# A change to a kernel

A Trainium2 kernel in raw Bass. Each change is traced through the code before it is run; then its result is given, and at the end why.

## The inputs

From the reference program:

~~~python
D_MODEL = 2048
BATCH = 1
SEQ = 256
DEPTH = 2
CTX_LEN = 256
GRID_W = 64
Q_BLOCK = 128
ROPE_THETA = 10000.0
EPS = 1e-6
GQA_HEADS = 8
GQA_KV_HEADS = 2
GQA_GROUP = GQA_HEADS // GQA_KV_HEADS
GQA_HEAD_DIM = 128
GQA_WIDTH = GQA_HEADS * GQA_HEAD_DIM
MLA_HEADS = 8
MLA_NOPE_DIM = 128
MLA_ROPE_DIM = 64
MLA_QK_DIM = MLA_NOPE_DIM + MLA_ROPE_DIM
MLA_V_DIM = 128
MLA_Q_RANK = 512
MLA_KV_RANK = 512
MLA_WIDTH = MLA_HEADS * MLA_V_DIM
D_MIX = GQA_WIDTH + MLA_WIDTH
IN_SIZES = (GQA_WIDTH, GQA_KV_HEADS * GQA_HEAD_DIM, GQA_KV_HEADS * GQA_HEAD_DIM, GQA_WIDTH,
            MLA_Q_RANK, MLA_KV_RANK, MLA_ROPE_DIM, MLA_WIDTH)
D_IN = GQA_WIDTH + 2 * GQA_KV_HEADS * GQA_HEAD_DIM + GQA_WIDTH + MLA_Q_RANK + MLA_KV_RANK + MLA_ROPE_DIM + MLA_WIDTH
D_POOL = D_MODEL // 2
D_ATTN = D_MODEL // 2
D_MIX_2 = D_POOL + D_ATTN
POOL_WINDOWS = (2, 4, 8, 16)
N_POOL_GROUPS = len(POOL_WINDOWS)
POOL_GROUP = D_POOL // N_POOL_GROUPS
DIFF_HEAD_DIM = 64
ROPE_BASE = 10000.0
def setup_inputs(seed=0):
    out = dict(first_inputs(seed))
    for name, value in second_inputs(seed + 1).items():
        if name != "x":
            out[name + "_2"] = value
    return out
def setup_inputs(seed=0):
    import zlib
    import numpy as np
    out = dict(_drawn_inputs(seed))
    spreads = {}
    factors = {'ctx': 3.554,
     'b_ada': 8.0,
     'norm_g': 8.0,
     'q_gain': 8.0,
     'k_gain': 8.0,
     'cq_gain': 8.0,
     'ckv_gain': 8.0,
     'w_uq': 3.374,
     'norm_w_2': 3.827,
     'pool_scale_2': 5.988,
     'q_norm_w_2': 8.0,
     'k_norm_w_2': 8.0,
     'lambda_q1_2': 3.451,
     'lambda_k1_2': 8.0,
     'lambda_k2_2': 7.483,
     'subln_w_2': 35.187}
    for name, (base, spread) in spreads.items():
        noise = np.random.default_rng([zlib.crc32(name.encode()), seed]).standard_normal(out[name].shape)
        drawn = base * np.exp(spread * noise) if base else spread * noise
        out[name] = __import__('jax').numpy.asarray(drawn.astype(out[name].dtype))
    for name, factor in factors.items():
        out[name] = (out[name] * factor).astype(out[name].dtype)
    return out
~~~

## The kernel

This version passes the check below. Parts that the changes do not touch are left out, as marked.

~~~python
from contextlib import ExitStack
import numpy as np
import concourse.bass as bass
from concourse import mybir
P = 128
D = 2048
KC = D // P
S = 256
T = 2 * S
HEADS = 8
HD = 128
KV_HEADS = 2
# ... lines 13 to 15 left out
LAYERS = 4
# ... lines 17 to 29 left out
ADA_QUADS = LAYERS * ADA_BLOCKS
ADA_RING = 6
OPEN_UNITS = 4 * (ADA_FIRST + 1)
ADA_SPANS = ((0, 2),) + tuple((layer, part) for layer in range(1, LAYERS) for part in range(3))
# ... lines 34 to 42 left out
LAT = slice(S, T)
# ... lines 44 to 46 left out
def plan_phases():
    phases = []
    at = dict.fromkeys(("slot", "group", "fd", "fa", "tfull", "ada", "sq", "ms", "root", "apply", "head", "kroot",
                        "knorm", "att", "qk", "sub", "perm", "step", "xsq"), 0)
    def add(kind, **kw):
        ph = dict(kind=kind, at=dict(at), **kw)
        phases.append(ph)
        return ph
    def linear(name, layer, pairs, toks, mode, evac, dst, ada=0, sync=False, heads=None, att=None, sub=None,
               ahead=0, off=0, ranks=None):
        add("linear", name=name, layer=layer, pairs=pairs, toks=toks, mode=mode, evac=evac, dst=dst, ada=ada,
            sync=sync, heads=heads or {}, att=att, sub=sub, ahead=ahead, off=off, ranks=ranks)
        at["slot"] += 8 * pairs
        at["group"] += 2 * pairs
        at["ada"] += ada
        at["sq"] += sum(1 for h in range(2 * pairs) if squares(name, h))
        if evac in ("copy", "res"):
            at["fd"] += 2 * pairs
        else:
            at["fa"] += 2 * pairs
            at["tfull"] += 2 * pairs
        if evac == "res":
            at["xsq"] += 2 * pairs - 1
        if sub:
            at["sub"] += HEADS
    def attention(layer, comps, scale, slots, both, wide=False):
        spans = [(q0 + qt * P, nk) for q0, nk in ([(S, T), (0, S)] if both else [(S, T)]) for qt in range(S // P)]
# ... lines 74 to 77 left out
        a = dict(steps=steps, comps=comps, scale=scale, at0=at["att"], qk0=at["qk"], layer=layer, wide=wide)
        assert wide or len(steps) + 1 <= slots
        at["att"] += len(steps)
# ... lines 81 to 86 left out
    at["step"] += KC
    at["apply"] += KC
    at["ada"] += ADA_FIRST
    for layer in range(LAYERS):
        both = layer % 2 == 0
        toks = ALL if both else LAT
        if layer > 0:
            add("root", layer=layer)
            add("apply", layer=layer, name="ada")
            at["apply"] += KC
        q_heads = {7: ("q", 0, 0), 8: ("q", 1, 0), 9: ("q", 0, 1), 11: ("q", 1, 1), 12: ("q", 2, 0), 14: ("q", 2, 1)}
        if layer < 2:
            linear("q", layer, 2, toks, "feat", "copy", "Q", heads=q_heads, ahead=5, ada=2)
            linear("kv", layer, 1, ALL, "kv", "copy", "KV", ada=1, heads=all_stages({0: ("q", 3), 1: ("k", 0)}))
            att = attention(layer, 1, HD ** -0.5, 34, both)
            att["first"] = at["slot"]
            linear("cq", layer, 1, toks, "feat", "copy", "C", att=att, ada=1)
            linear("ckv", layer, 1, ALL, "feat", "copy", "C", att=att, off=2, ada=1)
            linear("g_mla", layer, 2, toks, "feat", "silu", "G", att=att, ada=2)
            add("kr", layer=layer, att=att)
# ... lines 107 to 116 left out
            for name, groups, t, turn in (("cq", [("QN", g, "feat") for g in range(4)]
# ... lines 118 to 121 left out
                add("short", name=name, layer=layer, toks=t, evac=groups, turn=turn,
# ... lines 123 to 129 left out
            add("attn", layer=layer, att=attention(layer, 1, (HD + 64) ** -0.5, 0, both, True), name="mla")
        else:
# ... lines 132 to 136 left out
            att = attention(layer, 2, 64 ** -0.5, 34, both)
            att["first"] = at["slot"]
            linear("pool_v", layer, 2, toks, "feat", "copy", "Q", ada=ada, att=att)
            add("mix", layer=layer, att=att)
# ... lines 141 to 143 left out
            linear("pool_g", layer, 2, toks, "feat", "gate", "Q", ada=ada, att=att)
            linear("attn_g", layer, 2, toks, "feat", "gate", "G", ada=ada, sync=True, sub=True)
        add("ysplit", layer=layer, toks=toks)
        linear("out", layer, 4, toks, "feat", "res", "X", ada=4 if layer < LAYERS - 1 else 0, ahead=3)
# ... lines 148 to 154 left out
def build(nc, dram, out):
    PH = plan_phases()
    SLOTS = PH[-1]["end"]["slot"]
    ctx = ExitStack()
    with ctx:
# ... lines 160 to 168 left out
        hh = place("h_high", [P, KC, T], F32R)
        hl = place("h_low", [P, KC, T], F32R)
# ... lines 171 to 175 left out
        xT = place("x_residual", [P, KC, T])
# ... lines 177 to 194 left out
        sc_in = place("cond", [P, KC, 4])
        sc32 = place("cond_silu", [P, KC, 32])
        adaT = place("ada", [P, LAYERS * ADA_ROWS, 4])
        adaB = place("ada_bias", [P, LAYERS * ADA_ROWS])
        mod_scale = place("mod_scale", [P, KC, 2])
# ... lines 200 to 203 left out
        ropeA = place("rope_heads", [P, 2, S])
        ropeB = place("rope_mla", [P, 2, S])
        pool_v = place("pool_values", [P, 2, PAD + S + PAD])
        pool_s = place("pool_sums", [P, 2, PAD + S + PAD])
# ... lines 208 to 211 left out
        stat = place("softmax_stats", [P, 8, 4])
        eps_col = place("eps", [P, 1])
# ... lines 214 to 222 left out
        def sem(name):
            return ctx.enter_context(nc.semaphore(name))
# ... lines 225 to 242 left out
        perm_done, roped = sem("perm_done"), sem("roped")
        turn_perm, turned = sem("turn_perm"), sem("turned")
        sc_done, max_done, exp_done, p_done = sem("sc_done"), sem("max_done"), sem("exp_done"), sem("p_done")
        tr_done, pt_done, o_done, o_read = sem("tr_done"), sem("pt_done"), sem("o_done"), sem("o_read")
        sub_sq, sub_sum, sub_root, sub_normed = sem("sub_sq"), sem("sub_sum"), sem("sub_root"), sem("sub_normed")
        y_high, y_low = sem("y_high"), sem("y_low")
        pooled, mix_done = sem("pooled"), sem("mix_done")
        cond_in, table_in = sem("cond_in"), sem("table_in")
        const_in, x_in, x_out, rope_in = sem("const_in"), sem("x_in"), sem("x_out"), sem("rope_in")
        cond_zero, cond_ready, lam_sum, lam_exp = sem("cond_zero"), sem("cond_ready"), sem("lam_sum"), sem("lam_exp")
        ends = {e: sem(f"phase_end_{e}") for e in ("pe", "act", "dve")}
        own_act, own_dve, own_pool = sem("own_act"), sem("own_dve"), sem("own_pool")
# ... lines 255 to 261 stand in the diff
        def handed_over(pi, eng):
            ph = PH[pi]
            if pi > 0 and (ph["kind"] in HANDED or ph.get("sync")):
                for s in ends.values():
                    eng.wait_ge(s, pi)
        def rounds(ph, body):
            for i in range(ph["pairs"]):
                body(i)
        def columns_ready(layer, parts):
            return ADA_FIRST if layer == 0 and parts == 2 else \
                ADA_FIRST + ADA_SPANS.index((layer, parts - 1)) + 1
        def span_of(quad):
            return (quad - ADA_FIRST) // 4, (quad - ADA_FIRST) % 4
        FREE = []
        na = nd = 2
        for ph in PH:
            n = {"linear": 2 * ph.get("pairs", 0), "short": len(ph.get("evac", ())), "kr": 1, "mix": 4}.get(
                ph["kind"], 0)
            for g in range(n):
                if ph["kind"] == "linear" and ph["evac"] not in ("copy", "res"):
# ... lines 282 to 288 left out
        for ph in PH:
            FD_AT[ph["at"]["slot"]] = ph["at"]["fd"]
            if ph["kind"] == "linear" and ph["evac"] == "copy":
                for g in range(2 * ph["pairs"]):
# ... lines 293 to 299 left out
        for ph in PH:
# ... lines 301 to 306 left out
        for e, layer in enumerate(sorted(v[0] for v in SWAPS.values())):
            SWAP_DMAS.append(SWAP_DMAS[-1] + (2 if layer < 2 else 8))
        PARTS, n_parts = [], 0
        for ph in PH:
            PARTS.append(n_parts)
            if ph["kind"] == "opening" or (ph["kind"] == "apply" and ph["name"] == "ada"):
                n_parts += KC
# ... lines 314 to 327 left out
        gained = pool_s[:, :, 0:S]
        swapped = pool_s[:, :, 0:S]
# ... lines 330 to 340 left out
        def split_beside(pi, t, split):
            beside = {5: {3: 1, 5: 2, 7: 3, 10: 4, 13: 5}, 3: {3: 1, 7: 2, 11: 3}}[PH[pi + 1]["ahead"]]
            if t in beside:
                split(PH[pi + 1]["at"]["slot"] + beside[t])
# ... lines 345 to 348 left out
        def group_end(ph, i, j):
            return max(k for k, (g, _) in enumerate(slot_plan(ph, i)) if g == j) + 1
# ... lines 351 to 355 left out
        def att_step(ph, slot):
            if not ph.get("att"):
                return None
            s = slot - ph["att"]["first"]
            return s if s <= len(ph["att"]["steps"]) else None
# ... lines 361 to 363 left out
        def _(sp):
            ws, was = dram["w_slots"], dram["ada_slots"]
            def slot(n):
                if n >= RAW:
                    sp.wait_ge(slot_used, n - RAW + 1)
                sp.dma_start(raw[:, n % RAW, :], ws[n, :, :]).then_inc(raw_landed[n % RAW], 16)
                if n in SWAPS:
                    swap(*SWAPS[n])
            def swap(layer, kind, j, e):
                sp.wait_ge(freed_dve, GROUP_FREED[e])
                if kind == "k":
                    sp.wait_ge(k_normed, KNORMS[e] + 1)
                if e > 0:
                    sp.wait_ge(roped, e)
                buf = {"q": (Q, G), "k": (kb, k2)}[kind][layer // 2]
                half = 64 if layer < 2 else 16
                for p in range(0, P, half):
                    sp.dma_start(swapped[p:p + half, :, :], buf[p ^ half:(p ^ half) + half, 2 * j:2 * j + 2, LAT]
                                 ).then_inc(perm_done, 16)
            def unit(u):
                place, landed, _ = unit_place(u)
                used = u + 1 - (ADA_RING if u < OPEN_UNITS else 2)
# ... lines 386 to 393 stand in the diff
                        if opens(ph, i):
                            sp.dma_start(sc_in[:, :, :], dram["cond"]).then_inc(cond_in, 16)
                            sp.dma_start(consts.ap(), dram["consts"]).then_inc(const_in, 16)
                            sp.dma_start(xT[:, :, :], dram["x0"]).then_inc(x_in, 16)
                            for c in range(4):
                                for half in range(2):
                                    for u in range(8 * c + 4 * half, 8 * c + 4 * half + 4):
                                        unit(u)
                                    if c > 0:
                                        slot(2 * c + half)
                                if c == 0:
                                    slot(0)
                                    slot(1)
                            for u in range(4 * ADA_FIRST, OPEN_UNITS):
                                unit(u)
# ... lines 409 to 414 stand in the diff
                                for q in range(4):
                                    if ADA_AFTER[q] == k:
                                        unit(u0 + 4 * i + q)
                    rounds(ph, round_)
                elif ph["kind"] in ("short", "kr", "mix"):
                    for k in range(len(ph["evac"]) if ph["kind"] == "short" else 2):
                        slot(at["slot"] + k)
        @block.gpsimd
        def _(pool):
            own_n = [0]
            def step(ins):
                ins.then_inc(own_pool, 1)
                own_n[0] += 1
# ... lines 428 to 430 left out
            for ph in PH:
# ... lines 432 to 435 left out
                for n_tile, t in enumerate((6, 7, 4, 5, 2, 3, 0, 1)):
# ... lines 437 to 439 left out
                    pool.wait_ge(freed_dve, 2 + ph["at"]["fd"] + n_tile // 2 + 1)
                    own()
                    step(nc.gpsimd.tensor_copy(pool_v[:, seg, PAD:PAD + S], v))
                    src, dst, width = pool_v, pool_s, 1
                    while width < w:
                        n = S + w - 2 * width
# ... lines 446 to 450 left out
                    step(nc.gpsimd.tensor_scalar(dst[:, seg, 0:S], src[:, seg, lo:lo + S], 1.0 / w, None, ALU.mult))
                    own()
                    for side, a in ((0, 0), (1, S - PAD)):
# ... lines 454 to 456 left out
                    nc.gpsimd.tensor_tensor(v, dst[:, seg, 0:S], v, ALU.subtract).then_inc(pooled, 1)
                    pool.wait_ge(pooled, 8 * (ph["layer"] - 2) + n_tile + 1)
                    nc.gpsimd.memset(pool_v[:, seg, PAD + S:], 0.0)
                    step(nc.gpsimd.memset(pool_v[:, seg, 0:PAD], 0.0))
        @block.scalar
        def _(act):
# ... lines 463 to 475 left out
            def mean_and_root(mean, root, src, inv):
                nc.scalar.activation(mean, src, ACT.Identity, scale=inv, bias=eps_col[:, 0:1])
                return nc.scalar.activation(root, src, ACT.Sqrt, scale=inv, bias=eps_col[:, 0:1])
# ... lines 479 to 498 left out
                        nc.scalar.activation(tmp[:, sq + t % 2, 0:w], raw_c[:, t, :], ACT.Square).then_inc(sq_done, 1)
                if k == 1:
                    act.wait_ge(ms_done, at["ms"] + RC)
                    mean_and_root(tmp[:, mean, 0:w], tmp[:, root, 0:w], sums[:, 0:w], 1.0 / RANK).then_inc(root_done, 1)
                if k == 3:
                    for t in range(RC):
                        act.wait_ge(scaled, at["apply"] + t + 1)
                        nc.scalar.copy(high_c[:, t, :], raw_c[:, t, :]).then_inc(part_high, 1)
            def shift_chunk(layer, t, done):
                r, c = layer * ADA_ROWS + t, 2 * (layer // 2)
                act.wait_ge(scaled, done)
                for st in range(2):
                    tk = slice(st * S, (st + 1) * S)
# ... lines 512 to 520 stand in the diff
                act.wait_ge(ends["dve"], 1)
                act.wait_ge(x_in, 16)
                for t in range(KC):
                    if t >= 5:
                        act.wait_ge(x_added, t - 4)
                    nc.scalar.activation(square_place(t), xT[:, t, :], ACT.Square).then_inc(sq_done, 1)
                x_root(0)
                act.wait_ge(const_in, N_CONST)
                row_copy(0, 4)
                high(0)
                high(1)
                row_copy(1, 8)
                for c in range(4):
# ... lines 534 to 543 left out
                evac(0, 0)
                evac(0, 1)
# ... lines 546 to 558 left out
            def att_copy(a, s, src, dst, old):
                nk = a["steps"][s][2]
                act.wait_ge(tr_done, a["at0"] + s + 1)
                if s >= old:
                    act.wait_ge(o_done, a["at0"] + s - old + 1)
                nc.scalar.copy(dst[:, 0:nk], src[:, 0:nk]).then_inc(pt_done, 1)
            def att_exp(a, s, ring, t0):
                h, q0, nk = a["steps"][s]
                comps = a["comps"]
                for c in range(s * comps, (s + 1) * comps):
# ... lines 569 to 573 left out
                    nc.scalar.activation(tmp[:, t0 + c % ring, 0:nk], src, ACT.Exp,
                                         scale=a["scale"] if a["wide"] else q_rs[:, k:k + 1],
                                         bias=stat[:, c % 8, 1:2],
                                         accum_out=stat[:, c % 8, 2:3]).then_inc(exp_done, 1)
            def att_side(ph, slot):
                s = att_step(ph, slot)
                if s is None:
                    return
                a = ph["att"]
                copy_first = a["comps"] == 2
                if s >= 1 and copy_first:
                    att_copy(a, s - 1, B, tmp[:, 4, :], 1)
                if s < len(a["steps"]):
                    att_exp(a, s, 2, 2)
                if s >= 1 and not copy_first:
                    att_copy(a, s - 1, B, tmp[:, 4, :], 1)
            def sub_side(ph, k):
# ... lines 591 to 598 left out
                if t == 0:
                    act.wait_ge(o_read, ph["at"]["att"])
# ... lines 601 to 603 left out
            act.dma_start(sel.ap(), dram["select"]).then_inc(const_in, 16)
            act.dma_start(adaB.ap(), dram["ada_bias"]).then_inc(const_in, 16)
            act.dma_start(cols.ap(), dram["cols"]).then_inc(const_in, 16)
            for place_in, name in ((lamv, "lambdas"), (ropeA.ap(), "rope_gqa"), (ropeB.ap(), "rope_mla"),
                                   (pool_edge.ap(), "pool_edge")):
                act.dma_start(place_in, dram[name]).then_inc(table_in, 16)
            for pi, ph in enumerate(PH):
                at, kind = ph["at"], ph["kind"]
                handed_over(pi, act)
                if kind == "start":
# ... lines 614 to 617 left out
                    for c in range(2):
                        nc.scalar.copy(stat[:, 7, c:c + 1], sc32[:, c, 0:1]).then_inc(freed_act, 1)
                elif kind == "root":
                    x_root(ph["layer"])
                elif kind == "apply" and ph["name"] == "ada":
                    layer = ph["layer"]
                    act.wait_ge(ada_ready, columns_ready(layer, 2))
                    for t in range(KC):
                        shift_chunk(layer, t, at["apply"] + t + 1)
                        split_beside(pi, t, high)
                    if layer == 2:
                        act.wait_ge(x_final, KC)
                        act.dma_start(dram["x_scratch"], xT[:, :, LAT]).then_inc(x_out, 16)
                elif kind == "linear":
                    n0, par0 = at["slot"], at["group"] % 2
                    n = ph["toks"].stop - ph["toks"].start
                    def evac(i, j):
# ... lines 635 to 638 left out
                        if ph["evac"] == "res" and ph["layer"] == 1:
# ... lines 640 to 642 left out
                            for t in range(2):
                                c = COL["final"] + 2 * g + t
                                if g < 2 * ph["pairs"] - 1:
                                    act.wait_ge(freed_dve, 2 + at["fd"] + g + 1)
                                else:
                                    act.wait_ge(x_tile, 2 * ph["layer"] + t + 1)
                                    if t == 0:
                                        nc.scalar.activation(tmp[:, 0, :], xT[:, 2 * g, :],
                                                             ACT.Square).then_inc(x_tile_sq, 1)
                                dst = gained[:, t, :] if g == 0 else tmp[:, 4, t * S:(t + 1) * S]
                                nc.scalar.activation(dst, xT[:, 2 * g + t, LAT], ACT.Square,
                                                     scale=cols[:, c:c + 1]).then_inc(x_gained, 1)
                            return
                        if ph["evac"] == "res" and ph["layer"] < LAYERS - 1 and 2 * i + j == 2 * ph["pairs"] - 1:
                            act.wait_ge(x_tile, 2 * ph["layer"] + 1)
                            nc.scalar.activation(tmp[:, 0, :], xT[:, 4 * i + 2, :], ACT.Square).then_inc(x_tile_sq, 1)
                            return
                        if ph["evac"] not in ("silu", "gate"):
                            return
                        act.wait_ge(slot_used, n0 + 8 * i + 4 * (j + 1))
                        act.wait_ge(t_free, at["tfull"] + 2 * i + j + 1)
                        nc.scalar.activation(tmp[:, 0:2, 0:n], M[:, 2 * half:2 * half + 2, 0:n],
                                             ACT.Silu).then_inc(freed_act, 1)
                    def round_(i):
                        if opens(ph, i):
# ... lines 668 to 673 stand in the diff
                                evac(i, 0)
                            head_side(ph, 8 * i + k)
                            att_side(ph, n0 + 8 * i + k)
                            sub_side(ph, 8 * i + k)
                            rank_side(ph, 8 * i + k)
                            if k == ADA_COLUMN and i < ph["ada"]:
                                span, part = span_of(at["ada"] + i)
                                if part == 3:
                                    row_copy(ADA_FIRST + span, 4 * (at["ada"] + i) + 4)
                        evac(i, 1)
                    rounds(ph, round_)
                elif kind in ("short", "kr", "mix"):
                    for k in range(len(ph["evac"]) if kind == "short" else 2):
                        high(at["slot"] + k + 1)
                        att_side(ph, at["slot"] + k)
                        rank_side(ph, k)
                elif kind == "attn":
                    a = ph["att"]
                    for s in range(0, len(a["steps"]) + 2, 2):
                        for d in (s, s + 1):
                            if d >= 2:
                                att_copy(a, d - 2, SC[:, d % 2, :], tmp[:, 4 + d % 2, :], 2)
                            if d < len(a["steps"]):
# ... lines 697 to 709 stand in the diff
                        split_beside(pi, t, high)
                    if layer == 1:
                        act.dma_start(ropeA[:, :, :], dram["rope_diff"]).then_inc(rope_in, 16)
                elif kind == "store":
                    layer = ph["layer"]
                    act.wait_ge(freed_dve, 2 + at["fd"])
                    act.dma_start(out if layer == LAYERS - 1 else dram["x_scratch"],
                                  xT[:, :, LAT]).then_inc(x_out, 16)
                if pi < len(PH) - 1:
                    nc.scalar.drain().then_inc(ends["act"], 1)
            act.wait_ge(x_out, 16 * LAYERS)
        @block.vector
        def _(dve):
# ... lines 723 to 743 left out
            def span_columns(span):
                dve.wait_ge(ada_col, ADA_FIRST + span + 1)
                layer, part = ADA_SPANS[span]
                r = layer * ADA_ROWS + part * KC
                src = AD[:, 0:64].rearrange("p (m b c) -> p b m c", m=4, b=4)
                dst = adaT[:, r:r + KC, :].rearrange("p (b m) c -> p b m c", m=4)
                bias = adaB[:, r:r + KC].rearrange("p (b m) -> p b m", m=4)
# ... lines 751 to 764 left out
            def rank_side(ph, k):
# ... lines 766 to 780 left out
                if k == 3:
                    for t in range(RC):
                        dve.wait_ge(part_high, PARTS[PH.index(ph)] + t + 1)
                        nc.vector.tensor_tensor(low_c[:, t, :], raw_c[:, t, :], high_c[:, t, :].bitcast(F32),
                                                ALU.subtract).then_inc(part_low, 1)
            def scales(layer, t0, t1):
                r, c, g = layer * ADA_ROWS + KC, 2 * (layer // 2), COL["norm_g"] + KC * layer
# ... lines 788 to 790 left out
            def scale_chunk(t):
                for st in range(2):
                    tk = slice(st * S, (st + 1) * S)
                    last = nc.vector.scalar_tensor_tensor(xs(t)[:, tk], xT[:, t, tk], mod_scale[:, t, st:st + 1],
# ... lines 795 to 811 left out
            def low_chunk(layer, t, done):
                r, c = layer * ADA_ROWS + t, 2 * (layer // 2)
                dve.wait_ge(part_high, done)
                for st in range(2):
                    tk = slice(st * S, (st + 1) * S)
# ... lines 817 to 833 left out
            def opening(evac):
                for t in range(1, KC):
# ... lines 836 to 865 left out
                evac(0, 0)
                evac(0, 1)
            def head_side(ph, k):
# ... lines 869 to 890 left out
                if s == (3 if kind == "k" else 2 if j == 3 else 1):
                    dve.wait_ge(perm_done, 16 * SWAP_DMAS[e + 1])
                    x = buf[:, 2 * j:2 * j + 2, LAT]
# ... lines 894 to 899 left out
            def rotate(x, other, scratch, table, tiles):
                cos = table[:, 0:1, :].to_broadcast([P, tiles, S])
                sin = table[:, 1:2, :].to_broadcast([P, tiles, S])
# ... lines 903 to 906 left out
            def att_max(a, s, ring):
                h, q0, nk = a["steps"][s]
                comps = a["comps"]
                c0 = s * comps
                for c in range(c0, c0 + comps):
                    dve.wait_ge(sc_done, a["qk0"] + c + 1)
                    src = (M if a["wide"] else SC)[:, c % ring, 0:nk]
                    step(nc.vector.reduce_max(stat[:, c % 8, 0:1], src, AX.X))
                    own()
                    if a["wide"]:
                        last = nc.vector.tensor_scalar(stat[:, c % 8, 1:2], stat[:, c % 8, 0:1], -a["scale"], None,
                                                       ALU.mult)
                    else:
                        k = scale_col(a, h, q0, c - c0)
                        last = nc.vector.tensor_scalar(stat[:, c % 8, 1:2], stat[:, c % 8, 0:1],
                                                       q_rs[:, k:k + 1], -1.0, ALU.mult, ALU.mult)
                    last.then_inc(max_done, 1)
            def att_weights(a, s, ring, t0):
                nk = a["steps"][s][2]
                comps = a["comps"]
                c0 = s * comps
                dve.wait_ge(exp_done, a["qk0"] + c0 + comps)
                for c in range(c0, c0 + comps):
                    step(nc.vector.reciprocal(stat[:, c % 8, 3:4], stat[:, c % 8, 2:3]))
                own()
                p0, r0 = tmp[:, t0 + c0 % ring, 0:nk], stat[:, c0 % 8, 3:4]
                if comps == 1:
                    nc.vector.tensor_scalar(p0, p0, r0, None, ALU.mult).then_inc(p_done, 1)
                else:
                    l, r1 = a["layer"] - 2, stat[:, (c0 + 1) % 8, 3:4]
                    step(nc.vector.tensor_tensor(r1, r1, lam[:, l:l + 1], ALU.mult))
                    step(nc.vector.tensor_scalar(p0, p0, r0, None, ALU.mult))
                    own()
                    nc.vector.scalar_tensor_tensor(p0, tmp[:, t0 + (c0 + 1) % ring, 0:nk], r1, p0,
                                                   ALU.mult, ALU.add).then_inc(p_done, 1)
            def att_output(a, s, o):
                h, q0, _ = a["steps"][s]
                dve.wait_ge(o_done, a["at0"] + s + 1)
                if a["wide"]:
                    g = G[:, h, q0:q0 + P]
                    nc.vector.tensor_tensor(g, o, g, ALU.mult).then_inc(o_read, 1)
# ... lines 948 to 954 stand in the diff
                a = ph["att"]
# ... lines 956 to 964 stand in the diff
                    return
                t, toks = k // 2, ph["toks"]
                w = toks.stop - toks.start
                dve.wait_ge(sub_root, ph["at"]["sub"] + t + 1)
                step(inverse_root(tmp[:, 2, 0:w], tmp[:, 3, 0:w]))
                own()
                c = COL["subln"] + ph["layer"] - 2
                g = G[:, t, toks]
                nc.vector.scalar_tensor_tensor(g, g, cols[:, c:c + 1], tmp[:, 2, 0:w], ALU.mult,
                                               ALU.mult).then_inc(sub_normed, 1)
            for pi, ph in enumerate(PH):
                at, kind = ph["at"], ph["kind"]
                handed_over(pi, dve)
                if kind == "start":
                    step(nc.vector.memset(eps_col[:, :], EPS))
                    for c in range(2):
                        nc.vector.memset(stat[:, 4, c:c + 1], 0.0).then_inc(freed_dve, 1)
                    nc.vector.memset(stat[:, 5, 0:1], 0.0).then_inc(t_free, 1)
                    nc.vector.memset(sc32[:, :, :], 0.0).then_inc(cond_zero, 1)
                elif kind == "root":
                    layer = ph["layer"]
                    dve.wait_ge(ada_ready, columns_ready(layer, 2))
                    scales(layer, 0, KC)
                    if layer == 2:
                        own()
                        g = COL["final"]
                        step(nc.vector.tensor_tensor(mod_scale[:, :, 1], mod_scale[:, :, 1], cols[:, g:g + KC],
                                                     ALU.mult))
                    x_root(layer)
                elif kind == "apply":
# ... lines 995 to 997 left out
                    for t in range(KC):
                        scale_chunk(t)
                        dve.wait_ge(scaled, at["apply"] + t + 1)
                        if t >= 1:
                            low_chunk(layer, t - 1, PARTS[pi] + t)
                        split_beside(pi, t, low)
                    low_chunk(layer, KC - 1, PARTS[pi] + KC)
                    if layer == 2:
                        for t in range(KC):
                            x, c = xT[:, t, LAT], COL["final"] + t
                            nc.vector.scalar_tensor_tensor(x, x, cols[:, c:c + 1], SC[:, 0, LAT], ALU.mult,
                                                           ALU.mult).then_inc(x_final, 1)
                elif kind == "linear":
# ... lines 1011 to 1013 left out
                    if ph["evac"] == "res":
                        dve.wait_ge(x_in, X_IN[layer])
                        dve.wait_ge(ada_ready, columns_ready(layer, 3))
                    if ph["name"] in ("kv", "k") and layer > 0:
                        dve.wait_ge(x_out, 16 * layer)
                    def evac(i, j):
# ... lines 1020 to 1023 left out
                        if ph["evac"] == "copy":
# ... lines 1025 to 1044 left out
                        elif ph["evac"] == "res":
                            dve.wait_ge(slot_used, complete)
                            xg = xT[:, :, :].rearrange("p (g t) n -> p g t n", t=2)
                            gate = adaT[:, :, :].rearrange("p (g t) c -> p g t c", t=2)
                            base = (layer * ADA_ROWS + 2 * KC) // 2
                            for t in range(2):
                                for st in ((0, 1) if n == T else (1,)):
                                    c = 2 * (layer // 2) + st
                                    x = xg[:, g, t, st * S:(st + 1) * S]
                                    last = nc.vector.scalar_tensor_tensor(
                                        x, ps[:, t, (st * S if n == T else 0):(st * S if n == T else 0) + S],
                                        gate[:, g + base, t, c:c + 1], x, ALU.mult, ALU.add)
                                if g == 2 * ph["pairs"] - 1 and layer < LAYERS - 1:
                                    last = last.then_inc(x_tile, 1)
                                    if t == 1:
                                        dve.wait_ge(x_tile, 2 * layer + 2)
                                        last = nc.vector.tensor_tensor(tmp[:, 1, :], xT[:, 2 * g + 1, :],
                                                                       xT[:, 2 * g + 1, :], ALU.mult)
                            last.then_inc(freed_dve, 1)
                            if layer < LAYERS - 1 and g < 2 * ph["pairs"] - 1:
# ... lines 1065 to 1076 left out
                            if layer == 1 and g < 2 * ph["pairs"] - 1:
# ... lines 1078 to 1084 left out
                        else:
# ... lines 1086 to 1091 left out
                            if ph["evac"] == "silu":
# ... lines 1093 to 1095 left out
                    def round_(i):
                        if opens(ph, i):
                            opening(evac)
                            return
                        for k in range(8):
                            if 8 * i + k >= ph["ahead"]:
                                low(n0 + 8 * i + k + 1)
                            if k == evac_slot(ph, i):
                                evac(i, 0)
                            head_side(ph, 8 * i + k)
                            att_side(ph, n0 + 8 * i + k)
# ... lines 1107 to 1110 left out
                        evac(i, 1)
                    rounds(ph, round_)
                elif kind == "short":
                    toks, layer = ph["toks"], ph["layer"]
                    n = toks.stop - toks.start
                    for k, (name, g, mode) in enumerate(ph["evac"]):
                        low(at["slot"] + k + 1)
                        rank_side(ph, k)
                        if 1 <= k <= len(ph["turn"]):
                            turn, j = ph["turn"][k - 1]
                            x = (krb if turn == "KR" else qr)[:, j:j + 1, LAT]
# ... lines 1122 to 1124 left out
                            rotate(x, B[:, None, 0:S], tmp[:, 2:3, 0:S], ropeB, 1).then_inc(turned, 1)
# ... lines 1126 to 1131 left out
                        else:
                            buf = {"QN": qn, "QR": qr, "KN": kn}[name]
                            dst, ps = buf[:, 2 * g:2 * g + 2, toks], ps[:, :, 0:n]
                        nc.vector.tensor_copy(dst, ps).then_inc(freed_dve, 1)
                elif kind == "kr":
                    for k in range(2):
                        low(at["slot"] + k + 1)
                        att_side(ph, at["slot"] + k)
                    half = at["group"] % 2
                    dve.wait_ge(slot_used, at["slot"] + 2)
                    nc.vector.tensor_copy(krb[:, 0, :], M[:, 2 * half, :]).then_inc(freed_dve, 1)
                elif kind == "mix":
                    toks = ALL if ph["layer"] % 2 == 0 else LAT
# ... lines 1145 to 1151 stand in the diff
                            dve.wait_ge(mix_done, 4 * (ph["layer"] - 2) + m + 1)
                            for t in range(2):
                                c = COL["pool_scale"] + 8 * (ph["layer"] - 2) + 2 * pg + t
# ... lines 1155 to 1161 stand in the diff
                    for s in range(0, len(a["steps"]) + 4, 2):
                        if s < len(a["steps"]):
                            att_max(a, s, 4)
                            att_max(a, s + 1, 4)
                            att_weights(a, s, 4, 0)
                            att_weights(a, s + 1, 4, 0)
                        for d in (s - 3, s - 2):
                            if 0 <= d < len(a["steps"]):
                                att_output(a, d, outs[d % 2][:, 0:P])
                elif kind == "ysplit":
                    for t in range(2 * HEADS):
                        src = (Q if t < HEADS else G)[:, t % HEADS, ph["toks"]]
                        dve.wait_ge(y_high, 2 * HEADS * ph["layer"] + t + 1)
                        nc.vector.tensor_tensor(hl[:, t, ph["toks"]], src, hh[:, t, ph["toks"]].bitcast(F32),
                                                ALU.subtract).then_inc(y_low, 1)
                        split_beside(pi, t, low)
                if pi < len(PH) - 1:
                    nc.vector.drain().then_inc(ends["dve"], 1)
        @block.tensor
        def _(pe):
            def three(o, pairs, first, last, skip=False):
                for q, (a, b) in enumerate(pairs):
# ... lines 1184 to 1220 left out
            def x_broadcast(layer):
# ... lines 1222 to 1225 left out
                if layer == 2:
                    for tt in range(2):
                        ins = nc.tensor.matmul(SC[:, 0, S + tt * P:S + (tt + 1) * P],
# ... lines 1229 to 1250 left out
            def span_unit(u):
                span, part = span_of(u // 4)
                k = 4 * part + u % 4
# ... lines 1254 to 1257 left out
                for j in range(4):
                    ins = nc.tensor.matmul(AD[32 * j:32 * j + 32, :], sc32[:, k, :],
                                           place[:, j * 512:(j + 1) * 512], start=k == 0, stop=k == KC - 1)
# ... lines 1261 to 1329 left out
            def att_values(a, s, pt, o):
# ... lines 1331 to 1336 left out
                ins.then_inc(o_done, 1)
            def att_side(ph, slot, pos):
                s = att_step(ph, slot)
                if s is None:
                    return
                a = ph["att"]
                if pos == 1 and s >= 1:
                    if s >= 2:
                        pe.wait_ge(o_read, a["at0"] + s - 1)
                    att_transpose(a, s - 1, tmp[:, 2 + ((s - 1) * a["comps"]) % 2, :], B)
                if pos == (1 if s == 0 else 0) and s < len(a["steps"]):
                    if s == 0:
                        pe.wait_ge(roped, HEADS_DONE[a["layer"]])
                        pe.wait_ge(freed_dve, 2 + FD_AT[a["first"]])
                        pe.wait_ge(k_rooted, KROOTS_DONE[a["layer"]])
                    att_scores(a, s, 2)
                if pos == 3 and s >= 1:
                    att_values(a, s - 1, tmp[:, 4, :], B[:, 0:P])
# ... lines 1355 to 1360 left out
            for pi, ph in enumerate(PH):
                at, kind = ph["at"], ph["kind"]
                handed_over(pi, pe)
                if kind == "start":
                    pe.wait_ge(cond_ready, 1)
                elif kind == "linear":
                    n0, g0, u0, toks = at["slot"], at["group"], 4 * at["ada"], ph["toks"]
                    w = toks.stop - toks.start
                    def opening_part(h):
# ... lines 1370 to 1378 left out
                        ins = feature_chunk(k, j, kk, KS, hh[:, c, toks], hl[:, c, toks], w, c == 0, c == KC - 1)
                        if kk == KS - 1:
                            ins.then_inc(slot_used, 1)
                    def opening():
                        for u in range(8):
                            ada_unit(u)
                            if u == 3:
                                pe.wait_ge(x_added, KC - 1)
# ... lines 1387 to 1408 left out
                    def round_(i):
# ... lines 1410 to 1413 left out
                        for k, (j, s) in enumerate(slot_plan(ph, i)):
# ... lines 1415 to 1419 left out
                            for kk in range(KS):
                                c = KS * s + kk
                                first, last = c == 0, c == KC - 1
                                if slot_plan(ph, i) is PAIRED and j == 0:
                                    if ph["name"] == "out":
                                        pe.wait_ge(y_low, KC * ph["layer"] + c + 1)
                                    else:
                                        pe.wait_ge(part_low, PARTS[pi - 1] + c + 1)
# ... lines 1428 to 1434 left out
                                att_side(ph, n, kk)
# ... lines 1436 to 1445 left out
                    if ph["evac"] == "res" and ph["layer"] < LAYERS - 1:
                        layer, g = ph["layer"], 2 * ph["pairs"] - 1
# ... lines 1448 to 1456 left out
                        if layer == 1:
                            pe.wait_ge(x_gained, 2 * g + 2)
                            for t in range(2):
                                token_sums(tmp[:, 4, t * S:(t + 1) * S], 4, False)
# ... lines 1461 to 1464 left out
                elif kind == "short":
                    toks = ph["toks"]
                    w = toks.stop - toks.start
                    rh, rl = rank_places(PH[pi - 1])[2:4]
                    for k, (_, _, mode) in enumerate(ph["evac"]):
# ... lines 1470 to 1472 left out
                        for kk in range(KS):
                            if k == 0:
                                pe.wait_ge(part_low, PARTS[pi - 1] + kk + 1)
# ... lines 1476 to 1482 left out
                        if k < len(ph["turn"]):
# ... lines 1484 to 1488 left out
                            nc.tensor.matmul(B[:, 0:S], PERM_MLA, (krb if name == "KR" else qr)[:, j, LAT],
                                             start=True, stop=True).then_inc(turn_perm, 1)
                elif kind == "kr":
                    half = at["group"] % 2
                    free_half(at["group"])
                    for k in range(2):
                        n = at["slot"] + k
                        pe.wait_ge(low_done, n + 1)
                        for kk in range(8):
                            c = 8 * k + kk
                            ins = feature_chunk(n, half, kk, 8, hh[:, c, :], hl[:, c, :], T, c == 0, c == KC - 1,
# ... lines 1500 to 1502 left out
                            if kk % 2:
                                att_side(ph, n, kk // 2)
                elif kind == "mix":
                    toks = ALL if ph["layer"] % 2 == 0 else LAT
                    w = toks.stop - toks.start
                    for k in range(2):
                        n = at["slot"] + k
                        att_side(ph, n, 0)
                        pe.wait_ge(low_done, n + 1)
                        wr = raw[:, n % RAW, :].rearrange("p (e k f) -> p e k f", e=2, k=2)
                        for e in range(2):
# ... lines 1514 to 1525 left out
                            att_side(ph, n, (1, 3)[e])
                elif kind == "attn":
                    a = ph["att"]
# ... lines 1529 to 1541 left out
                if pi < len(PH) - 1:
                    nc.tensor.drain().then_inc(ends["pe"], 1)
COL_SIZES = dict(q_gain=2, k_gain=2, cq=2 * RC, ckv=2 * RC, norm_g=4 * KC, final=KC, pool_scale=16, q_norm=2,
# ... lines 1545 to 1549 left out
def tables():
# ... lines 1551 to 1558 left out
    row = np.repeat(np.arange(S // GRID_W, dtype=f), GRID_W)
    col = np.tile(np.arange(GRID_W, dtype=f), S // GRID_W)
# ... lines 1561 to 1574 left out
    for g, w in enumerate(WINDOWS):
# ... lines 1576 to 1595 left out
    for layer in range(2):
# ... lines 1597 to 1609 left out
    for layer in range(2):
# ... lines 1611 to 1622 left out
def layout(i):
    def tiles(x):
        return np.ascontiguousarray(x.reshape(-1, KC, P).transpose(2, 1, 0))
    ada = np.stack([i["w_ada"][0], i["w_ada"][1], i["w_ada_2"][0], i["w_ada_2"][1]])
    first = ada[0].reshape(4, 4, P, ADA_BLOCKS, 512).transpose(3, 0, 2, 1, 4)[list(ADA_ORDER[:ADA_FIRST])]
    spans = ada.reshape(LAYERS, KC, P, 3, ADA_UNIT).transpose(0, 3, 1, 2, 4)
    spans = [spans[layer, part].reshape(-1, P, ADA_UNIT) for layer, part in ADA_SPANS]
# ... lines 1630 to 1636 left out
    a = dict(
        w_slots=weight_slots(i),
        ada_slots=ada,
        x0=tiles(np.concatenate([i["ctx"][0], i["x"][0]])),
        ctx2=tiles(i["ctx_2"][0]),
        cond=cond.reshape(4, KC, P).transpose(2, 1, 0),
# ... lines 1643 to 1647 left out
def kernel(**inputs):
# ... lines 1649 to 1652 left out
    dram = {k: nc.dram_tensor(k, v.shape, F32, kind="ExternalInput").ap() for k, v in arrays.items()}
    dram["x_scratch"] = nc.dram_tensor("x_scratch", (P, KC, S), F32, kind="Internal").ap()
    out = nc.dram_tensor("out", (P, KC, S), F32, kind="ExternalOutput").ap()
    build(nc, dram, out)
    r = run_bass_kernel_spmd(nc, [arrays], core_ids=[0])
    return np.ascontiguousarray(r.results[0]["out"].transpose(2, 1, 0)).reshape(1, S, D)
~~~

## The check

Each version is built for the chip and then run in the instruction-level simulator with its race detector on. The run must end, and the outputs must be finite and agree with the reference within bounds. A version can fail by a data race, a semaphore race, a deadlock, NaN or inf, wrong values, a read of memory that it has not written, or a refusal by the build. The simulator fills memory that was never written with NaN and refuses most reads of bytes that still belong to an earlier tile.

## Change 1, to the kernel above

~~~diff
--- before.py
+++ after.py
@@ -255,7 +255,8 @@
         block = ctx.enter_context(nc.Block())
         N_CONST = 16 * 4
         N_TABLES = 16 * 4
-        X_IN = {0: 32, 1: 64, 2: 96, 3: 112}
+        X_IN = {0: 64, 1: 160, 2: 192, 3: 208}
+        KR_CHUNK = 12
         ADA_AFTER = (1, 1, 5, 5)
         ADA_COLUMN = 6
         HANDED = ("start", "attn", "ysplit")
@@ -386,8 +387,22 @@
                 if used > 0:
                     sp.wait_ge(ada_used, used)
                 sp.dma_start(place, was[u, :, :]).then_inc(landed, 16)
-            for ph in PH:
+            def x_again(layer, c0, c1):
+                if layer == 0:
+                    sp.dma_start(xT[:, c0:c1, :], dram["x0"][:, c0:c1, :]).then_inc(x_in, 16)
+                    return
+                sp.dma_start(xT[:, c0:c1, LAT], dram["x_scratch"][:, c0:c1, :]).then_inc(x_in, 16)
+                if layer < 3:
+                    sp.dma_start(xT[:, c0:c1, 0:S], dram["ctx2"][:, c0:c1, :]).then_inc(x_in, 16)
+            for pi, ph in enumerate(PH):
                 at = ph["at"]
+                if ph["kind"] == "attn":
+                    for s in ends.values():
+                        sp.wait_ge(s, pi)
+                    if ph["layer"] > 0:
+                        sp.wait_ge(x_out, 16 * ph["layer"])
+                    x_again(ph["layer"], 0, KR_CHUNK)
+                    x_again(ph["layer"], KR_CHUNK + 1, KC)
                 if ph["kind"] == "linear":
                     n0, u0 = at["slot"], 4 * at["ada"]
                     def round_(i):
@@ -409,6 +424,14 @@
                             return
                         for k in range(8):
                             slot(n0 + 8 * i + k)
+                            if ph["name"] == "out" and ph["layer"] < 2 and (i, k) == (0, 3):
+                                for s in ends.values():
+                                    sp.wait_ge(s, pi - 1)
+                                x_again(ph["layer"], KR_CHUNK, KR_CHUNK + 1)
+                            if ph["name"] == "attn_g" and (i, k) == (0, 5):
+                                sp.wait_ge(o_done, at["att"])
+                                sp.wait_ge(x_out, 16 * ph["layer"])
+                                x_again(ph["layer"], 0, KC)
                             if ph["name"] == "out" and ph["layer"] < 2 and i == 0 and k == 0:
                                 sp.wait_ge(slot_used, n0)
                             if i < ph["ada"] and k in ADA_AFTER:
@@ -512,9 +535,12 @@
                     last = nc.scalar.activation(hh[:, t, tk], xs(t)[:, tk], ACT.Identity,
                                                 bias=adaT[:, r, c + st:c + st + 1])
                 last.then_inc(part_high, 1)
+            def root_table():
+                nc.scalar.activation(stat[:, 7, 3:4], eps_col[:, 0:1], ACT.Sqrt)
             def x_root(layer):
                 n = 6 if layer == 2 else 4
-                nc.scalar.activation(stat[:, 7, 3:4], eps_col[:, 0:1], ACT.Sqrt)
+                if layer == 0:
+                    root_table()
                 act.wait_ge(x_var, layer + 1)
                 nc.scalar.activation(x_rs[:, 0:n], x_ms[:, 0:n], ACT.Sqrt).then_inc(x_rooted, 1)
             def opening(evac):
@@ -668,6 +694,8 @@
                             opening(evac)
                             return
                         for k in range(8):
+                            if ph["evac"] == "res" and ph["layer"] < LAYERS - 1 and (i, k) == (ph["pairs"] - 1, 6):
+                                root_table()
                             if 8 * i + k >= ph["ahead"]:
                                 high(n0 + 8 * i + k + 1)
                             if k == evac_slot(ph, i):
@@ -697,13 +725,6 @@
                                 att_exp(a, d, 4, 0)
                 elif kind == "ysplit":
                     layer = ph["layer"]
-                    if layer == 0:
-                        act.dma_start(xT[:, :, :], dram["x0"]).then_inc(x_in, 16)
-                    else:
-                        act.wait_ge(x_out, 16 * layer)
-                        act.dma_start(xT[:, :, LAT], dram["x_scratch"]).then_inc(x_in, 16)
-                        if layer < 3:
-                            act.dma_start(xT[:, :, 0:S], dram["ctx2"]).then_inc(x_in, 16)
                     for t in range(2 * HEADS):
                         src = (Q if t < HEADS else G)[:, t % HEADS, ph["toks"]]
                         nc.scalar.copy(hh[:, t, ph["toks"]], src).then_inc(y_high, 1)
@@ -948,7 +969,7 @@
                 else:
                     dst = (Q if a["comps"] == 1 else G)[:, h, q0:q0 + P]
                     nc.vector.tensor_copy(dst, o).then_inc(o_read, 1)
-            def att_side(ph, slot):
+            def att_side(ph, slot, part=None):
                 s = att_step(ph, slot)
                 if s is None:
                     return
@@ -956,9 +977,11 @@
                 if s < len(a["steps"]):
                     if s == 0:
                         dve.wait_ge(q_scaled, a["layer"] + 1)
-                    att_max(a, s, 2)
-                    att_weights(a, s, 2, 2)
-                if s >= 1:
+                    if part in (None, "max"):
+                        att_max(a, s, 2)
+                    if part in (None, "weights"):
+                        att_weights(a, s, 2, 2)
+                if s >= 1 and part in (None, "output"):
                     att_output(a, s - 1, B[:, 0:P])
             def sub_side(ph, k):
                 if not ph["sub"] or k % 2 == 0:
@@ -1145,7 +1168,10 @@
                     n = toks.stop - toks.start
                     for k in range(2):
                         low(at["slot"] + k + 1)
+                        att_side(ph, at["slot"] + k, "max")
                         for e in range(2):
+                            if e == 1:
+                                att_side(ph, at["slot"] + k, "weights")
                             m = 2 * k + e
                             pg = 3 - m
                             half = (at["group"] + m) % 2
@@ -1155,7 +1181,7 @@
                                 last = nc.vector.tensor_scalar(Q[:, 2 * pg + t, toks], M[:, 2 * half + t, 0:n],
                                                                cols[:, c:c + 1], None, ALU.mult)
                             last.then_inc(freed_dve, 1)
-                        att_side(ph, at["slot"] + k)
+                        att_side(ph, at["slot"] + k, "output")
                 elif kind == "attn":
                     a = ph["att"]
                     outs = (B, AD)
~~~

### Trace

1. The hunks in order.
 - `X_IN` becomes 64, 160, 192, 208. `KR_CHUNK = 12` is new.
 - SP gains `x_again`, which loads parts of `xT` and raises `x_in`. In `attn` phases SP waits for all three `ends` to reach `pi`, then loads chunks 0..11 and 13..15.
 - SP in `out` of layers 0 and 1, after slot (0,3): a wait for `ends` at `pi - 1`, then chunk 12. SP in `attn_g`, after slot (0,5): waits on `o_done` and `x_out`, then all of `xT`.
 - ACT: the dummy Sqrt writing `stat[:, 7, 3:4]` moves to round `pairs - 1`, slot 6 of `out`, for layers 0..2.
 - ACT `ysplit`: the three loads of `xT` and their `x_out` wait go.
 - DVE `att_side` takes a `part`. In `mix` it is called as max, weights, output around the evacuations.

2. Do the `x_in` counts agree? The opening gives 16. Layer 0 issues `(0, 12)`, `(13, 16)` and `(12, 13)`, 16 each: 64. Layer 1 issues three pieces with two DMAs each: 96 more, 160. Layer 2 issues two: 192. Layer 3 skips `ctx2` and issues one: 208. DVE's `dve.wait_ge(x_in, X_IN[layer])` needs every increment issued so far, so no partial completion can meet it. This closes.

3. Root table. The write to `stat[:, 7, 3:4]` now falls in `out`. That phase follows `ysplit`, which is in `HANDED`, so every engine has ended the attention that used `stat`. The next DVE write there is a reciprocal behind `dve.wait_ge(exp_done, ...)`, raised later on ACT. `eps_col` is written in `start`. The added instruction closes.

4. The `mix` split. DVE order is `att_max(s)`, evacuation e=0, `att_weights(s)`, evacuation e=1, output s-1. Could weights at e=1 wait on something behind evacuation e=1? Weights need `exp_done` for s. With two components ACT copies first, needing `tr_done` of s-1, which PE gives at pos 1, after the e=0 matmuls (`att_side(ph, n, (1, 3)[e])`). The first evacuation of the current slot is already behind DVE, and the half that e=0 reuses belongs to an earlier group. The e=1 evacuation is not needed for that transpose. The printed lines show no cycle.

5. `attn_g`, layers 2 and 3. `at["att"]` counts all steps of the layer. Layer 2 has 8 heads by 4 query tiles = 32 steps, so the last values fall at attention slot 32. `pool_v` gives 16 slots, `mix` 2, `pool_g` 16, so slot 32 lies in `pool_g`, before `attn_g`. SP has already issued those slots, so the `o_done` wait is satisfiable. PE matmuls complete in program order according to the Trainium skill's page on TensorE, so the last `o_done` also covers earlier reads of K and V by PE. Which buffers share bytes with `xT` is left out.

6. SP in the `attn` phase, first met in layer 0. Its stream is one program in phase order: the slots of each `short`, then at `attn`

 `for s in ends.values(): sp.wait_ge(s, pi)`

 and only afterwards, in the `out` phase, `slot(n0 + 8 * i + k)`. `ends["act"]` rises once per phase, by `nc.scalar.drain().then_inc(ends["act"], 1)`. A value of `pi` therefore means that phases 0..pi-1 have all ended, the last one before `attn` included. Question: does that last phase need anything that SP issues only after the wait?

7. Before `attn`, the printed plan adds `short` phases for the ranks. SP issues for a short of length L exactly `slot(at["slot"] + k)`, k = 0..L-1. ACT in the same phase runs `high(at["slot"] + k + 1)` for k = 0..L-1, and DVE runs `low(at["slot"] + k + 1)`. First trip: slot base+1, which SP supplies in the same phase if L > 1. Last trip, k = L-1: slot base+L, the first slot of the next phase that has slots.

8. Which phase is that? `attn` and `ysplit` issue no slots in SP's code: the only branches with slots are `linear` and `("short", "kr", "mix")`. So base+L is `n0` of `out`. Might slot `n0` be split elsewhere instead? In `ysplit`, `split_beside` with `ahead` 3 uses `{3: 1, 7: 2, 11: 3}`, giving `n0+1`, `n0+2`, `n0+3`. In `out`, `if 8 * i + k >= ph["ahead"]` begins with `low(n0+4)`. Slot `n0` is missing from both, so the last `short` is its place. The one-ahead pattern is consistent.

9. The bodies of `high` and `low` are left out, but they split the weights in `raw`, which SP fills with `.then_inc(raw_landed[n % RAW], 16)`. A split of slot `n0` has to wait for that load. In the old code SP had no wait at `attn`, so it ran on to `slot(n0)` once `slot_used` allowed, and the split finished before attention.

10. The waits after the change, in layer 0:
 - ACT in the last `short` waits for slot `n0` to land, and DVE likewise.
 - `slot(n0)` stands on SP behind `sp.wait_ge(ends["act"], pi)` and `sp.wait_ge(ends["dve"], pi)`.
 - `ends["act"]` reaches `pi` only after the drain that follows ACT's `high(n0)`.
 This is a cycle. Could an earlier SP line issue `slot(n0)`? The opening issues slots 0..7, linear rounds issue their own eight, and shorts their own L; none looks ahead.

11. The remaining SP wait, in `out` at (0,3), asks for `ends` at `pi - 1`, meaning that `attn` has ended. By then `n0..n0+3` are issued, which are exactly the slots `ysplit` splits, so that point has no such cycle. The hazard is confined to the `attn` hunk.

12. Weighing. Whether chunks 0..11 and 13..15 are dead at `attn` rests on left-out placement lines, and no fault there is shown. The cycle of step 10 depends on no schedule: SP waits for the end of a phase whose last split needs a slot SP has not issued. It is met in layer 0, before any load by `x_again` starts. The one reservation is the unseen body of `high` and `low`. The forecast is a hang in layer 0, before its MLA attention.

Verdict before the run: it deadlocks (chance of passing: 7 in 100).

### Result

The version deadlocked.

~~~text
DeadlockException: Deadlock detected!
simulate(): machine quiescent with 7 timeline(s) still parked — deadlock:
  Core 0: ACT waits for SP, SP waits for ACT.
  Core 0: ACT is stuck at I-2679 (EventSemaphore, just before kernel.py:493): raw_landed0 (Sem100) is 352 and must be >= 368. SP I-418 (DMACopy, kernel.py:370) would add 16, but comes 3 instructions after I-414, where SP is stuck; 102 more instructions would add to it.
  Core 0: SP is stuck at I-414 (EventSemaphore, just before kernel.py:392): phase_end_act (Sem176) is 10 and must be >= 11. ACT I-2681 (Drain, just before kernel.py:600) would add 1, but comes 2 instructions after I-2679, where ACT is stuck; 41 more instructions would add to it.
  Core 0: PL is stuck at I-1717 (EventSemaphore, just before kernel.py:465): freed_dve (Sem114) is 26 and must be >= 81. DVE I-6301 (TensorCopy, kernel.py:1158) would add 1, but comes 1 instruction after I-6299, where DVE is stuck; 97 more instructions would add to it.
  Core 0: PE is stuck at I-13442 (EventSemaphore, just before kernel.py:1329): phase_end_act (Sem176) is 10 and must be >= 11. ACT I-2681 (Drain, just before kernel.py:600) would add 1, but comes 2 instructions after I-2679, where ACT is stuck; 41 more instructions would add to it.
  Core 0: DVE is stuck at I-6299 (TensorTensor, kernel.py:754): high_done (Sem110) is 88 and must be >= 89. ACT I-2680 (TensorCopy, kernel.py:493) would add 1, but comes 1 instruction after I-2679, where ACT is stuck; 411 more instructions would add to it.
~~~

## Trying a fix

Step 10 found this cycle. ACT's raw_landed0 at 352, short of 368, awaits slot n0 of `out`, from SP's I-418; SP holds that behind phase_end_act, 10 of 11. The slot must go before the `ends` waits and not be issued again in `out`.

~~~diff
--- before.py
+++ after.py
@@ -398,4 +398,5 @@
                 at = ph["at"]
                 if ph["kind"] == "attn":
+                    slot(at["slot"])
                     for s in ends.values():
                         sp.wait_ge(s, pi)
@@ -424,5 +425,6 @@
                             return
                         for k in range(8):
-                            slot(n0 + 8 * i + k)
+                            if ph["name"] != "out" or ph["layer"] >= 2 or (i, k) != (0, 0):
+                                slot(n0 + 8 * i + k)
                             if ph["name"] == "out" and ph["layer"] < 2 and (i, k) == (0, 3):
                                 for s in ends.values():
~~~

`attn` issues no slots, so `at["slot"]` there equals `n0` of `out`. The load keeps its order and its `slot_used` guard, and each slot is still issued once. ACT and DVE can then end the last `short`. The early loads of `xT` now run for the first time; the left-out placement may put attention operands under chunks 0..11 or 13..15, and the `attn_g` load carries the same doubt. A pass is likelier than not. Chance of passing: 69 in 100.

The patched version passed the check.

The run confirms that slot `n0` can load ahead of the `ends` waits, and that the early loads of `xT`, doubtful in the forecast, pass this check; the patched version was not run on a chip. The patch cures the fault and adds no wait. It gives up nothing of the change. The wait for the phases before `attn`, with its loads, could instead stand in `out`, after `slot(n0)`.

## Why change 1 failed

The rule comes from the code and the message: SP must not wait for the end of a phase that still needs a load SP issues later. Before the change SP had no wait at `attn`, so the first slot of `out` followed the slots of the `short` phases, held only by `slot_used`.

A chip would hang too: the Trainium skill's page on debugging hangs lists unsatisfiable semaphore waits as a cause (not run).

The trace in hindsight. The forecast was right. Steps 7 to 10 decided it.

Step 10 says "DVE likewise" of waiting for the slot to land; the message shows DVE waiting on `high_done`, 88 of 89. Step 11 says `n0..n0+3` are "exactly the slots `ysplit` splits"; by step 8 these are `n0+1` to `n0+3`, and `n0` belongs to the `short`.

Steps 8 and 9 rested on left-out plan lines and on the unseen bodies of `high` and `low`; the message bears both out. Step 5 assumed that nothing in the left-out lines stands between `mix` and `pool_g`. The deadlocked run never reached the edits of steps 4 and 5; the patched version keeps them and passes. It also keeps the early loads of `xT`, about which step 12 left a doubt.

To carry over. When a wait for the end of earlier phases is added to a load queue, check whether those phases still consume a load that the same queue issues after the wait, above all where consumers work one slot ahead across a phase boundary.
